# A change to a kernel

A Trainium2 kernel in raw Bass for eight cores. Each change is traced through the code before it is run; then its result is given, and at the end why.

## The inputs

From the reference program:

~~~python
D_MODEL = 1024
BATCH = 1
SEQ = 256
DEPTH = 1
PLE_DIM = 256
MOBA_HEADS = 8
MOBA_HEAD_DIM = 64
MOBA_BLOCK = 256
MOBA_TOPK = 3
MOBA_Q_CHUNK = 32
ROPE_THETA = 500000.0
PARTIAL_ROT = MOBA_HEAD_DIM // 4
MOBA_W = MOBA_HEADS * MOBA_HEAD_DIM
MLA_HEADS = 8
MLA_Q_LORA = 512
MLA_KV_LORA = 256
MLA_NOPE = 64
MLA_ROPE = 32
MLA_V = 64
MLA_QK = MLA_NOPE + MLA_ROPE
MLA_ROPE_THETA = 10000.0
ATTN_Q_BLOCK = 128
PEER_HEADS = 8
PEER_N_KEYS = 128
PEER_N_EXPERTS = PEER_N_KEYS * PEER_N_KEYS
PEER_KEY_DIM = 256
PEER_TOPK = 16
PEER_TOKEN_CHUNK = 128
N_BRANCH = 2
IN_SPLITS = [MOBA_W, 2 * MOBA_W, 3 * MOBA_W, 3 * MOBA_W + MLA_Q_LORA,
             3 * MOBA_W + MLA_Q_LORA + MLA_KV_LORA,
             3 * MOBA_W + MLA_Q_LORA + MLA_KV_LORA + MLA_ROPE,
             3 * MOBA_W + MLA_Q_LORA + MLA_KV_LORA + MLA_ROPE + D_MODEL]
IN_COLS = 3 * MOBA_W + MLA_Q_LORA + MLA_KV_LORA + MLA_ROPE + N_BRANCH * D_MODEL
DEEPNORM_ALPHA = (2.0 * DEPTH) ** 0.25
NEG_INF = -1e30
def setup_inputs(seed: int = 0) -> dict:
    key = jax.random.key(seed)
    ks = jax.random.split(key, 24)
    f32 = jnp.float32
    L, D = DEPTH, D_MODEL
    def nrm(k, shape, scale):
        return jax.random.normal(k, shape, f32) * scale
    return {
        "x": nrm(ks[0], (BATCH, SEQ, D), 1.0),
        "p": nrm(ks[1], (DEPTH, BATCH, SEQ, PLE_DIM), 1.0),
        "w_in": nrm(ks[2], (L, D, IN_COLS), D ** -0.5),
        "b_gates": nrm(ks[3], (L, N_BRANCH, D), 0.02),
        "mla_q_norm": 1.0 + nrm(ks[4], (L, MLA_Q_LORA), 0.02),
        "w_q_up": nrm(ks[5], (L, MLA_Q_LORA, MLA_HEADS * MLA_QK), MLA_Q_LORA ** -0.5),
        "mla_kv_norm": 1.0 + nrm(ks[6], (L, MLA_KV_LORA), 0.02),
        "w_kv_up": nrm(ks[7], (L, MLA_KV_LORA, MLA_HEADS * (MLA_NOPE + MLA_V)), MLA_KV_LORA ** -0.5),
        "w_branch_moba": nrm(ks[8], (L, MOBA_W, D), MOBA_W ** -0.5),
        "w_branch_mla": nrm(ks[9], (L, MLA_HEADS * MLA_V, D), (MLA_HEADS * MLA_V) ** -0.5),
        "w_out": nrm(ks[10], (L, D, D), D ** -0.5 * DEEPNORM_BETA),
        "ln1_g": 1.0 + nrm(ks[11], (L, D), 0.02),
        "ln1_b": nrm(ks[12], (L, D), 0.02),
        "peer_w_q": nrm(ks[13], (L, D, PEER_HEADS * PEER_KEY_DIM), D ** -0.5),
        "peer_sub_keys": nrm(ks[14], (L, PEER_HEADS, 2, PEER_N_KEYS, PEER_KEY_DIM // 2), (PEER_KEY_DIM // 2) ** -0.5),
        "peer_u": nrm(ks[15], (L, PEER_N_EXPERTS, D), D ** -0.5),
        "peer_v": nrm(ks[16], (L, PEER_N_EXPERTS, D), DEEPNORM_BETA),
        "w_ple_proj": nrm(ks[17], (L, PLE_DIM, D), PLE_DIM ** -0.5 * DEEPNORM_BETA),
        "w_ple_gate": nrm(ks[18], (L, D, D), D ** -0.5),
        "b_ple_gate": nrm(ks[19], (L, D), 0.02),
        "ln2_g": 1.0 + nrm(ks[20], (L, D), 0.02),
        "ln2_b": nrm(ks[21], (L, D), 0.02),
    }
def setup_inputs(seed=0):
    import zlib
    import numpy as np
    out = dict(_drawn_inputs(seed))
    spreads = {}
    factors = {'b_gates': 8.0,
     'mla_q_norm': 7.383,
     'mla_kv_norm': 5.68,
     'b_ple_gate': 30.446,
     'ln2_g': 8.792,
     'ln2_b': 8.126}
    for name, (base, spread) in spreads.items():
        noise = np.random.default_rng([zlib.crc32(name.encode()), seed]).standard_normal(out[name].shape)
        drawn = base * np.exp(spread * noise) if base else spread * noise
        out[name] = __import__('jax').numpy.asarray(drawn.astype(out[name].dtype))
    for name, factor in factors.items():
        out[name] = (out[name] * factor).astype(out[name].dtype)
    return out
~~~

## The kernel

This version passes the check below. Parts that the changes do not touch are left out, as marked.

~~~python
from contextlib import ExitStack
import numpy as np
import concourse.bass as bass
from concourse import mybir
CORES = 8
P = 128
D = 1024
T = 256
NT = T // P
KD = D // P
TC = T // CORES
Q = P // TC
DQ = D // Q
KQ = DQ // P
H = 8
DH = 64
ROT = DH // 4
QLORA, KVLORA, ROPE = 512, 256, 32
DQK = DH + ROPE
W = H * DH
Q0, K0, V0, CQ0, CKV0 = 0, W, 2 * W, 3 * W, 3 * W + QLORA
GATE0 = CKV0 + KVLORA + ROPE
CKR = KVLORA + ROPE
KL, KK, KW = QLORA // P, KVLORA // P, W // P
PH, NK, DKH, TK = 8, 128, 128, 16
HP = 2 * PH
HQ = HP // Q
PLE = 256
KP = PLE // P
EXPERTS = NK * NK
GATHERS = PH * TK // Q
SLOTS = 8
LATE = 2
PLE_EARLY = 3
WE = 4
ROUTE_BANKS = ((4, 5, 6), (0, 1, 3))
ALPHA = 2.0 ** 0.25
LN_EPS, RMS_EPS = 1e-5, 1e-6
NEG = -1e30
LOWEST = -3.0e38
F32 = mybir.dt.float32
U32 = mybir.dt.uint32
ALU = mybir.AluOpType
ACT = mybir.ActivationFunctionType
AX_X = mybir.AxisListType.X
C_ID, C_TOK, C_IOTA, C_POS, C_ROPE = 0, P, P + TC, P + TC + TK, P + TC + TK + 1
ROPE_W = 2 * ROT + 2 * ROPE
OWN = NT
C_QN = C_ROPE + (NT + 1) * ROPE_W
C_KVN = C_QN + KL
C_P = C_KVN + KK
C_COLS = C_P + KP * TC
R_GATE, R_LN1, R_PLE, R_LN2 = 0, 2, 4, 5
ROWS = 7
R_POS, R_SEL = ROWS * DQ, ROWS * DQ + T
ROW_CHUNKS = R_SEL // 512
KB = 1024
class Steps:
    def __init__(self, sem):
        self.sem = sem
        self.n = 0
    def done(self, ins):
        ins.then_inc(self.sem, 1)
        self.n += 1
    def wait(self, eng):
        eng.wait_ge(self.sem, self.n)
def memory(nc):
    m = {}
    base = -(-nc.sbuf_base // 32) * 32
    def put(name, shape, off, dt=F32):
        m[name] = nc.alloc_sbuf_tensor_at(name, shape, dt, offset=base + off)
        return off + -(-int(np.prod(shape[1:])) * 4 // 32) * 32
# ... lines 73 to 76 left out
    assert o <= b
    put("w_br", [P, 2, KW, D], a)
    put("pwq1", [P, KD, D], a)
    o = put("w_q", [P, KD, W], b)
    o = put("w_cq", [P, KD, QLORA], o)
    assert o <= c
    put("w_gate1", [P, KD, D], b)
    put("pwq0", [P, KD, D], b)
    o = put("w_q_up", [P, KL, H * DQK], c)
    o = put("w_kv_up", [P, KK, 2 * W], o)
    assert o <= d
    o = put("subk", [P, HP, NK], c)
    put("w_ple_proj", [P, KP, D], o)
    put("w_gate0", [P, KD, D], d)
    put("w_out", [P, KD, D], d)
    put("w_ple_gate", [P, KD, D], d)
    for s in range(SLOTS):
        half = SLOTS // 2
        put(f"uv{s}", [P, 2 * D], (b if s < half else a) + s % half * 2 * D * 4)
    o = put("consts", [P, C_COLS], d + 32 * KB)
    o = put("rows", [P, ROWS, DQ], o)
    o = put("mask", [P, T], o)
    o = put("x_own", [P, DQ], o)
    o = put("select", [P, Q, Q, TC], o)
    o = put("avg", [P, P], o)
# ... lines 102 to 155 left out
    assert t <= o
    o = put("y", [P, 2, P], o)
    o = put("yT", [P, 2, P], o)
    o = put("sig", [P, 2, DQ], o)
    o = put("mergedT", [P, KQ, P], o)
    o = put("z", [P, DQ], o)
    o = put("h", [P, DQ], o)
    o = put("hT", [P, KQ, P], o)
    assert base + o <= nc.sbuf_usable_end, (base + o, nc.sbuf_usable_end)
    return m
PIECES = {"xT": 4, "w_ckv": 4, "rows4": 1, "consts": 1, "w_k": 2, "w_q": 1, "w_v": 2, "w_cq": 1, "w_kv_up": 1, "w_q_up": 1,
          "w_gate0": 1, "w_gate1": 1, "w_br": 2, "w_out": 4, "subk": 1, "pwq0": 4, "pwq1": 4, "w_ple_gate": KD,
          "w_ple_proj": KP}
SIGNALS = (
    "rows_full rows_ready x_own_full x_own_ready ckv_full k_full q_full cq_full cq_mean_full v_full ckvT_full krT_full kT_full qT_full cqT_full qup_full knT_full "
    "vm_full gate_full qmT_full scores_full probsT_full y_full yT_full branch_full mergedT_full mix_full mean_full "
    "var_full hT_full hrep_full pq_full pqT_full sims_full proj_full rT_full logits_full mean2_full var2_full "
    "ckv_squared cq_squared k_copied q_copied cq_copied krT_ready kT_ready qz_ready v_ready knT_ready vm_ready "
    "qm_split sig_ready probs_ready probsT_ready yT_ready mergedT_ready hT_ready hrep_ready pq_ready pqT_ready "
    "ckv_root cq_root std_ready std2_ready centred centred2 gate_exp gelu_ready ple_sig rT_even rT_odd "
    "zeroed consts_made ckv_ready k_roped q_roped ckvT_ready cqT_ready qm_roped nmax_ready gate_biased y_ready merged_ready "
    "mean_part var_part h_ready experts_ready gate_in dot_ready diag_ready r_ready mean2_part var2_part out_ready "
    "late_experts_ready out_written values_done dve_step").split()
def rope(nc, dve, dv, src, dst, tmp, table, heads, rot, done):
    half = rot // 2
    cos = table[:, 0:rot].unsqueeze(1).to_broadcast([P, heads, rot])
    sin = table[:, rot:2 * rot].unsqueeze(1).to_broadcast([P, heads, rot])
    a, b = (tmp[:, i, 0:heads * rot].rearrange("p (h d) -> p h d", d=rot) for i in range(2))
    dv.done(nc.vector.tensor_tensor(a, src, cos, ALU.mult))
    dv.done(nc.vector.tensor_tensor(b[:, :, 0:half], src[:, :, half:rot], sin[:, :, 0:half], ALU.mult))
    dv.done(nc.vector.tensor_tensor(b[:, :, half:rot], src[:, :, 0:half], sin[:, :, half:rot], ALU.mult))
    dv.wait(dve)
    done.done(nc.vector.tensor_tensor(dst, a, b, ALU.add))
    done.wait(dve)
def program(nc, io):
    m = memory(nc)
    ident = m["consts"][:, C_ID:C_ID + P]
    tok = m["consts"][:, C_TOK:C_TOK + TC]
    iota16 = m["consts"][:, C_IOTA:C_IOTA + TK]
    pT = m["consts"][:, C_P:C_P + KP * TC].rearrange("p (k t) -> p k t", k=KP)
    rows, small = m["rows"], m["small"]
    ss, rs = small[:, 0:NT], small[:, NT:2 * NT]
    cq_ss, cq_rs = small[:, 4:5], small[:, 5:6]
    mx, nmx, den, rden = (small[:, 8 + 4 * i:12 + 4 * i] for i in range(4))
    sums, squares, root = (small[:, 32 + 2 * i:34 + 2 * i] for i in range(3))
    r_sum = small[:, 38:39]
    nbest, total, inverse = small[:, 64:66], small[:, 66:68], small[:, 68:70]
    warm, rms_eps, ln_eps = small[:, 70:72], small[:, 72:73], small[:, 73:74]
    with ExitStack() as ctx:
        ps = [ctx.enter_context(nc.psum_tensor(f"bank{b}", [P, 512], F32)) for b in range(8)]
        s = {n: ctx.enter_context(nc.semaphore(n)) for n in SIGNALS}
        loaded = {n: [ctx.enter_context(nc.semaphore(f"{n}_piece{i}_in")) for i in range(count)] for n, count in PIECES.items()}
        v_in = [ctx.enter_context(nc.semaphore(f"late_v{i}_in")) for i in range(LATE)]
        uv_in = [ctx.enter_context(nc.semaphore(f"uv_slot{i}_in")) for i in range(SLOTS)]
        block = ctx.enter_context(nc.Block())
        def tile(bank, c, a, b):
            return ps[bank][c * TC:(c + 1) * TC, a:b]
        def cut(x, c):
            return x[:, c * TC:(c + 1) * TC]
        def arrived(eng, name, k=0):
            steps = m[name].shape[1] // PIECES[name]
            if k % steps == 0:
                eng.wait_ge(loaded[name][k // steps], 16)
        @block.sync
        def _(sp):
            def load(name, pieces=None):
                steps = m[name].shape[1] // PIECES[name]
                for i in range(PIECES[name]) if pieces is None else pieces:
                    k = slice(i * steps, (i + 1) * steps)
                    sp.dma_start(m[name][:, k], io[name][:, k]).then_inc(loaded[name][i], 16)
            for i in range(PIECES["xT"]):
                load("xT", [i])
                load("w_ckv", [i])
            for name in ("rows4", "consts", "w_k", "w_q", "w_cq", "w_v", "w_kv_up", "w_q_up", "w_gate0"):
                load(name)
            sp.wait_ge(s["cq_full"], 1)
            load("w_gate1")
            sp.wait_ge(s["v_full"], 1)
            load("w_br")
            sp.wait_ge(s["gate_full"], 1)
            load("w_out")
            sp.wait_ge(s["gate_full"], 2)
            load("pwq0")
            sp.wait_ge(s["qup_full"], 1)
            sp.wait_ge(s["vm_full"], NT)
            load("subk")
            sp.wait_ge(s["branch_full"], 2)
            load("pwq1")
            sp.wait_ge(s["mix_full"], 1)
            load("w_ple_gate", range(PLE_EARLY))
            sp.wait_ge(s["out_ready"], 1)
            sp.dma_start(io["out"], m["y_out"][:]).then_inc(s["out_written"], 16)
            sp.wait_ge(s["out_written"], 16)
        @block.gpsimd
        def _(pool):
            def gather(dst, table, index, arrived):
                pool.indirect_dma_start(out=dst, out_offset=None, in_=table, in_offset=bass.IndirectOffsetOnAxis(ap=index, axis=0)
                                        ).then_inc(arrived, 16)
            for g in range(GATHERS - LATE):
                if g % TK == 0:
                    pool.wait_ge(s["experts_ready"], g // TK + 1)
                if g >= SLOTS:
                    pool.wait_ge(s["values_done"], g - SLOTS + 1)
                else:
                    pool.wait_ge(s["pq_full"], g // (SLOTS // 2) + 1)
                gather(m[f"uv{g % SLOTS}"][:], io["uv"], m["expert"][:, g:g + 1], uv_in[g % SLOTS])
            halves = io["uv"].rearrange("e (w d) -> (e w) d", w=2)
            pool.wait_ge(s["late_experts_ready"], 1)
            for w in range(2):
                for i in range(LATE):
                    g = GATHERS - LATE + i
                    pool.wait_ge(s["values_done"], g - SLOTS + 1)
                    gather(m[f"uv{g % SLOTS}"][:, w * D:(w + 1) * D], halves, m["half_row"][:, w, i:i + 1],
                           (uv_in[g % SLOTS], v_in[i])[w])
            for k in range(PLE_EARLY, KD):
                pool.dma_start(m["w_ple_gate"][:, k], io["w_ple_gate"][:, k]).then_inc(loaded["w_ple_gate"][k], 16)
            for k in range(KP):
                pool.dma_start(m["w_ple_proj"][:, k], io["w_ple_proj"][:, k]).then_inc(loaded["w_ple_proj"][k], 16)
        @block.tensor
        def _(pe):
            def all_tokens(name, bank, full):
                cols = m[name].shape[2]
                for k in range(KD):
                    arrived(pe, name, k)
                    for n in range(NT):
                        last = nc.tensor.matmul(ps[bank + n][:, 0:cols], m["xT"][:, k, n * P:(n + 1) * P],
                                                m[name][:, k, :], start=(k == 0), stop=(k == KD - 1))
                last.then_inc(full, 1)
            def quartered(bank, at, cols, stationary, name, first=True, part=None):
                w = m[name] if part is None else m[name][:, part]
                if part is not None:
                    arrived(pe, name, part)
                for k in range(w.shape[1]):
                    if part is None:
                        arrived(pe, name, k)
                    for c in range(Q):
                        last = nc.tensor.matmul(tile(bank, c, at, at + cols), stationary(k), w[:, k, c * cols:(c + 1) * cols],
                                                start=(first and k == 0), stop=(k == w.shape[1] - 1))
                return last
            def turn(bank, at, x, width=P):
                return nc.tensor.transpose(ps[bank][0:width, at:at + P], x, ident)
# ... lines 297 to 306 left out
            for i in range(ROW_CHUNKS):
                nc.tensor.matmul(ps[4 + i][:, :], m["rows4"][:, R_SEL:R_SEL + P], m["rows4"][:, i * 512:(i + 1) * 512],
                                 start=True, stop=True).then_inc(s["rows_full"], 1)
            all_tokens("w_k", 2, s["k_full"])
            arrived(pe, "consts")
# ... lines 312 to 323 left out
            last.then_inc(s["krT_full"], 1)
            quartered(6, 0, P, own, "w_q").then_inc(s["q_full"], 1)
            pe.wait_ge(s["x_own_ready"], 1)
            quartered(7, 0, P, own, "w_cq").then_inc(s["cq_full"], 1)
            for n in range(NT):
                pe.wait_ge(s["k_roped"], n + 1)
# ... lines 330 to 338 left out
            pe.wait_ge(s["cq_squared"], 1)
            nc.tensor.matmul(ps[3][:, 0:1], m["avg"][:], cq_ss, start=True, stop=True).then_inc(s["cq_mean_full"], 1)
            arrived(pe, "w_kv_up")
            pe.wait_ge(s["ckvT_ready"], 1)
# ... lines 343 to 381 left out
            for b in range(2):
# ... lines 383 to 386 left out
                last.then_inc(s["probsT_full"], 1)
            quartered(3, 0, DQ, own, "w_gate1").then_inc(s["gate_full"], 1)
            for b, values in enumerate(("v", "vm")):
                pe.wait_ge(s["probsT_ready"], b + 1)
# ... lines 391 to 400 left out
            for b in range(2):
                pe.wait_ge(s["yT_ready"], b + 1)
                quartered(4 + b, 0, DQ, lambda k: cut(m["yT"][:, b, :], k), "w_br", part=b).then_inc(s["branch_full"], 1)
            pe.wait_ge(s["merged_ready"], 1)
            for i in range(KQ):
                last = turn(6, i * P, m["z"][:, i * P:(i + 1) * P])
            last.then_inc(s["mergedT_full"], 1)
            pe.wait_ge(s["mergedT_ready"], 1)
            quartered(7, 0, DQ, of("mergedT"), "w_out").then_inc(s["mix_full"], 1)
            pe.wait_ge(s["mean_part"], 1)
            nc.tensor.matmul(ps[0][:, 0:1], m["avg"][:], sums[:, 0:1], start=True, stop=True).then_inc(s["mean_full"], 1)
            pe.wait_ge(s["var_part"], 1)
            nc.tensor.matmul(ps[0][:, 2:3], m["avg"][:], squares[:, 0:1], start=True, stop=True).then_inc(s["var_full"], 1)
            pe.wait_ge(s["h_ready"], 1)
            for i in range(KQ):
                last = turn(1, i * P, m["h"][:, i * P:(i + 1) * P])
            last.then_inc(s["hT_full"], 1)
            def repeat(c):
                nc.tensor.matmul(ps[(2, 7)[c // 2]][:, c % 2 * DQ:(c % 2 + 1) * DQ], m["select"][:, c].rearrange("p j t -> p (j t)"),
                                 m["h"][:], start=True, stop=True).then_inc(s["hrep_full"], 1)
            repeat(0)
            pe.wait_ge(s["hT_ready"], 1)
            for e, (pq, turned, sims) in enumerate(ROUTE_BANKS):
                quartered(pq, 0, 2 * DKH, of("hT"), f"pwq{e}").then_inc(s["pq_full"], 1)
                pe.wait_ge(s["pq_ready"], e + 1)
                for i in range(2):
# ... lines 427 to 442 left out
            for g in range(GATHERS):
                pe.wait_ge(s["diag_ready"], g + 1)
                if g >= GATHERS - LATE:
                    pe.wait_ge(v_in[g - GATHERS + LATE], 16)
                for c in range(Q):
                    last = nc.tensor.matmul(tile(7, c, 0, DQ), m["w_diag"][:, g % WE, :],
                                            m[f"uv{g % SLOTS}"][:, D + c * DQ:D + (c + 1) * DQ],
                                            start=(g == 0), stop=(g == GATHERS - 1))
                last.then_inc(s["values_done"], 1)
            pe.wait_ge(s["r_ready"], 1)
            for i in range(KQ):
                turn((1, 5)[i], 0, m["r"][:, i * P:(i + 1) * P]).then_inc(s["rT_full"], 1)
            pe.wait_ge(s["rT_even"], 1)
            pe.wait_ge(s["rT_odd"], 1)
            quartered(4, 0, DQ, of("rT"), "w_ple_gate", first=False).then_inc(s["logits_full"], 1)
            quartered(2, 0, DQ, lambda k: pT[:, k, :], "w_ple_proj").then_inc(s["proj_full"], 1)
            nc.tensor.matmul(ps[0][:, 0:1], m["avg"][:], r_sum, start=True, stop=False)
            pe.wait_ge(s["mean2_part"], 1)
            nc.tensor.matmul(ps[0][:, 0:1], m["avg"][:], sums[:, 1:2], start=False, stop=True).then_inc(s["mean2_full"], 1)
            pe.wait_ge(s["var2_part"], 1)
            nc.tensor.matmul(ps[0][:, 2:3], m["avg"][:], squares[:, 1:2], start=True, stop=True).then_inc(s["var2_full"], 1)
        @block.scalar
        def _(act):
            def copy(dst, src):
                return nc.scalar.activation(dst, src, ACT.Copy)
            def spread(i, z, centred, var_part, var_full, std_ready):
                nc.scalar.activation(warm[:, 0:1], ident[:, 0:1], ACT.Sqrt)
                act.wait_ge(centred, 1)
                nc.scalar.activation(m["squared"][:], z, ACT.Square, accum_out=squares[:, i:i + 1]).then_inc(var_part, 1)
                act.wait_ge(var_full, 1)
                nc.scalar.activation(root[:, i:i + 1], ps[0][:, 2:3], ACT.Sqrt, bias=ln_eps).then_inc(std_ready, 1)
            act.wait_ge(s["ckv_full"], 1)
            for n in range(NT):
                nc.scalar.activation(m["sig"][:, n, :], ps[n][:, 0:KVLORA], ACT.Square,
                                     accum_out=ss[:, n:n + 1]).then_inc(s["ckv_squared"], 1)
            act.wait_ge(s["zeroed"], 1)
            act.wait_ge(s["ckv_squared"], NT)
            nc.scalar.activation(rs, ss, ACT.Sqrt, bias=rms_eps, scale=1.0 / KVLORA).then_inc(s["ckv_root"], 1)
            for i in range(ROW_CHUNKS):
                act.wait_ge(s["rows_full"], i + 1)
# ... lines 483 to 493 left out
            act.wait_ge(s["cq_full"], 1)
            nc.scalar.activation(m["z"][:, 0:P], ps[7][:, 0:P], ACT.Square, accum_out=cq_ss).then_inc(s["cq_squared"], 1)
            copy(m["cq"][:], ps[7][:, 0:P]).then_inc(s["cq_copied"], 1)
            for n in range(NT):
# ... lines 498 to 508 left out
            act.wait_ge(s["cq_mean_full"], 1)
            nc.scalar.activation(cq_rs, ps[3][:, 0:1], ACT.Sqrt, bias=rms_eps, scale=float(D) / QLORA).then_inc(s["cq_root"], 1)
            for i in range(2):
                act.wait_ge(s["knT_full"], i + 1)
# ... lines 513 to 521 left out
            for i in range(4):
                act.wait_ge(s["nmax_ready"], i + 1)
                nc.scalar.activation(m["probs"][:, i, :], m["probs"][:, i, :], ACT.Exp, bias=nmx[:, i:i + 1],
                                     accum_out=den[:, i:i + 1]).then_inc(s["probs_ready"], 1)
            for b in range(2):
                act.wait_ge(s["probsT_full"], b + 1)
# ... lines 528 to 548 left out
            for e in range(2):
                last = nc.scalar.activation(m["ex"][:, e, :], m["best"][:, e, :], ACT.Exp, bias=nbest[:, e:e + 1],
                                            accum_out=total[:, e:e + 1])
            last.then_inc(s["gate_exp"], 1)
            for g in range(GATHERS):
                act.wait_ge(s["dot_ready"], g + 1)
                nc.scalar.activation(m["act_gelu"][:, g:g + 1], m["act"][:, g:g + 1], ACT.Gelu).then_inc(s["gelu_ready"], 1)
            nc.scalar.activation(warm[:, 1:2], ident[:, 0:1], ACT.Sigmoid)
            act.wait_ge(s["rT_full"], 1)
            copy(m["rT"][:, 0, :], ps[1][:, 0:P]).then_inc(s["rT_even"], 1)
            act.wait_ge(s["logits_full"], 1)
            nc.scalar.activation(m["ple"][:], ps[4][:, 0:DQ], ACT.Sigmoid).then_inc(s["ple_sig"], 1)
            spread(1, m["z2"][:], s["centred2"], s["var2_part"], s["var2_full"], s["std2_ready"])
        @block.vector
        def _(dve):
            dv = Steps(s["dve_step"])
            ckv_ready, k_roped, q_roped, qm_roped = (Steps(x) for x in (s["ckv_ready"], s["k_roped"], s["q_roped"], s["qm_roped"]))
            def table(which, rot):
                o = C_ROPE + which * ROPE_W + (0 if rot == ROT else 2 * ROT)
                return m["consts"][:, o:o + 2 * rot]
            def scale_and_shift(i, z, gain, std_ready, out, done):
                dv.done(nc.vector.tensor_tensor(out, z, rows[:, gain, :], ALU.mult))
                dve.wait_ge(std_ready, 1)
                dv.done(nc.vector.reciprocal(root[:, i:i + 1], root[:, i:i + 1]))
                dv.wait(dve)
                nc.vector.scalar_tensor_tensor(out=out, in0=out, scalar=root[:, i:i + 1], in1=rows[:, gain + 1, :],
                                               op0=ALU.mult, op1=ALU.add).then_inc(done, 1)
            nc.vector.memset(rms_eps, RMS_EPS)
            nc.vector.memset(ln_eps, LN_EPS)
# ... lines 578 to 582 left out
            nc.vector.tensor_scalar(m["avg"][:].rearrange("p (j t) -> p j t", j=Q), tok.unsqueeze(1).to_broadcast([P, Q, TC]),
                                    1.0 / D, None, ALU.mult)
            dve.wait_ge(s["rows_ready"], ROW_CHUNKS)
            nc.vector.tensor_scalar(m["mask"][:], ps[3 + ROW_CHUNKS][:, R_POS % 512:R_POS % 512 + T],
                                    m["consts"][:, C_POS:C_POS + 1], NEG, ALU.is_gt, ALU.mult).then_inc(s["consts_made"], 1)
            dve.wait_ge(s["ckv_root"], 1)
            dv.done(nc.vector.reciprocal(rs, rs))
            dv.wait(dve)
            for n in range(NT):
                dv.done(nc.vector.tensor_scalar(m["ckv"][:, n, 0:KVLORA], ps[n][:, 0:KVLORA], rs[:, n:n + 1], None, ALU.mult))
# ... lines 593 to 599 left out
            nc.vector.tensor_tensor(m["ckvT"][:], ps[0][:, :].rearrange("p (k t) -> p k t", t=T),
                                    m["consts"][:, C_KVN:C_KVN + KK].unsqueeze(2).to_broadcast([P, KK, T]),
                                    ALU.mult).then_inc(s["ckvT_ready"], 1)
            dve.wait_ge(s["q_copied"], 1)
            x = m["q"][:].rearrange("p (h d) -> p h d", d=DH)[:, :, 0:ROT]
            rope(nc, dve, dv, x, x, m["rope_tmp"], table(OWN, ROT), 2, ROT, q_roped)
            dve.wait_ge(s["cq_root"], 1)
            dv.done(nc.vector.reciprocal(cq_rs, cq_rs))
            dve.wait_ge(s["cqT_full"], 1)
            nc.vector.tensor_tensor(m["cqT"][:].rearrange("p (c t) -> p c t", c=Q),
                                    ps[7][:, P:2 * P].rearrange("p (c t) -> p c t", c=Q),
                                    m["consts"][:, C_QN:C_QN + KL].unsqueeze(2).to_broadcast([P, KL, TC]),
                                    ALU.mult).then_inc(s["cqT_ready"], 1)
            dv.wait(dve)
            dve.wait_ge(s["qup_full"], 1)
            qm_roped.done(nc.vector.tensor_scalar(m["qm"][:], ps[7][:, 2 * P:2 * P + 2 * DQK], cq_rs, None, ALU.mult))
            qm_roped.wait(dve)
            x = m["qm"][:, P:2 * DQK].rearrange("p (e d) -> p e d", e=2)
            rope(nc, dve, dv, x, x, m["rope_tmp"], table(OWN, ROPE), 2, ROPE, qm_roped)
            for i in range(4):
                b, e = divmod(i, 2)
                dve.wait_ge(s["scores_full"], b + 1)
                dv.done(nc.vector.tensor_tensor_reduce(
                    out=m["probs"][:, i, :], in0=ps[4 + b][:, e * T:(e + 1) * T], in1=m["mask"][:],
                    scale=(DH ** -0.5, DQK ** -0.5)[b], scalar=LOWEST, op0=ALU.add, op1=ALU.max, accum_out=mx[:, i:i + 1]))
                dv.wait(dve)
                nc.vector.tensor_scalar(nmx[:, i:i + 1], mx[:, i:i + 1], -1.0, None, ALU.mult).then_inc(s["nmax_ready"], 1)
            dve.wait_ge(s["gate_full"], 1)
            nc.vector.tensor_tensor(m["sig"][:, 0, :], ps[2][:, 0:DQ], rows[:, R_GATE, :], ALU.add).then_inc(s["gate_biased"], 1)
            dve.wait_ge(s["probs_ready"], 4)
            dv.done(nc.vector.reciprocal(rden, den))
            dv.wait(dve)
            for b in range(2):
                dve.wait_ge(s["y_full"], b + 1)
                for e in range(2):
                    i = 2 * b + e
                    nc.vector.tensor_scalar(m["y"][:, b, e * DH:(e + 1) * DH], ps[b][:, e * DH:(e + 1) * DH],
                                            rden[:, i:i + 1], None, ALU.mult).then_inc(s["y_ready"], 1)
            dve.wait_ge(s["gate_full"], 2)
            nc.vector.tensor_tensor(m["sig"][:, 1, :], ps[3][:, 0:DQ], rows[:, R_GATE + 1, :], ALU.add).then_inc(s["gate_biased"], 1)
# ... lines 640 to 652 left out
            def top16(pairs):
                for src, _, vals, _ in pairs:
                    dv.done(nc.vector.max(vals[:, 0:8], src))
                dv.wait(dve)
                for src, rest, vals, idx in pairs:
                    dv.done(nc.vector.match_replace(rest, vals[:, 0:8], src, LOWEST))
                    dv.done(nc.vector.max_index(idx[:, 0:8], vals[:, 0:8], src))
                dv.wait(dve)
                for _, rest, vals, _ in pairs:
                    dv.done(nc.vector.max(vals[:, 8:16], rest))
                dv.wait(dve)
                for _, rest, vals, idx in pairs:
                    dv.done(nc.vector.max_index(idx[:, 8:16], vals[:, 8:16], rest))
                dv.wait(dve)
            for e in range(2):
                dve.wait_ge(s["sims_full"], e + 1)
# ... lines 669 to 673 left out
                dv.done(nc.vector.tensor_tensor(m["cand"][:, e, :].rearrange("p (a b) -> p a b", a=TK),
                                                m["topv"][:, 2 * e, :].unsqueeze(2).to_broadcast(grid),
                                                m["topv"][:, 2 * e + 1, :].unsqueeze(1).to_broadcast(grid), ALU.add))
                dv.wait(dve)
                top16([(m["cand"][:, e, :], m["cand2"][:, e, :], m["best"][:, e, :], m["bpos"][:, e, :])])
                dv.done(nc.vector.tensor_scalar(m["bab"][:, e, 0, :], m["bpos"][:, e, :], 4, None, ALU.logical_shift_right))
                dv.done(nc.vector.tensor_scalar(m["bab"][:, e, 1, :], m["bpos"][:, e, :], TK - 1, None, ALU.bitwise_and))
                dv.wait(dve)
                dv.done(nc.vector.tensor_copy(m["babf"][:, e], m["bab"][:, e]))
                dv.wait(dve)
                eq = m["eq"][:, e]
                dv.done(nc.vector.tensor_tensor(
                    eq, m["babf"][:, e].rearrange("p s k -> p (s k)").unsqueeze(2).to_broadcast([P, 2 * TK, TK]),
                    iota16.unsqueeze(1).to_broadcast([P, 2 * TK, TK]), ALU.is_equal))
                dv.wait(dve)
                eq4 = eq.rearrange("p (s k) a -> p s k a", s=2)
                dv.done(nc.vector.tensor_tensor(eq4, eq4, m["topf"][:, two, :].unsqueeze(2).to_broadcast([P, 2, TK, TK]),
                                                ALU.mult))
                dv.wait(dve)
                dv.done(nc.vector.tensor_reduce(m["key"][:, e].rearrange("p s k -> p (s k)"), eq, AX_X, ALU.add))
                dv.wait(dve)
                nc.vector.scalar_tensor_tensor(out=m["expert"][:, e * TK:(e + 1) * TK], in0=m["key"][:, e, 0, :],
                                               scalar=float(NK), in1=m["key"][:, e, 1, :], op0=ALU.mult,
                                               op1=ALU.add).then_inc(s["experts_ready"], 1)
            last = slice(TK - LATE, TK)
            dv.done(nc.vector.scalar_tensor_tensor(out=m["expert_last"][:], in0=m["key"][:, 1, 0, last], scalar=float(NK),
                                                   in1=m["key"][:, 1, 1, last], op0=ALU.mult, op1=ALU.add))
            dv.wait(dve)
            dv.done(nc.vector.tensor_scalar(m["half_row"][:, 0, :], m["expert_last"][:], 2.0, None, ALU.mult))
            nc.vector.tensor_scalar(m["half_row"][:, 1, :], m["expert_last"][:], 2.0, 1.0, ALU.mult,
                                    ALU.add).then_inc(s["late_experts_ready"], 1)
            nc.vector.tensor_scalar(nbest, m["best"][:, :, 0], -1.0, None, ALU.mult).then_inc(s["gate_in"], 1)
            dve.wait_ge(s["gate_exp"], 1)
            dv.done(nc.vector.reciprocal(inverse, total))
            dv.wait(dve)
            for e in range(2):
                dv.done(nc.vector.tensor_scalar(m["gates"][:, e * TK:(e + 1) * TK], m["ex"][:, e, :], inverse[:, e:e + 1],
                                                None, ALU.mult))
            dv.wait(dve)
            def diagonal(g):
                dve.wait_ge(s["gelu_ready"], g + 1)
                if g >= WE:
                    dve.wait_ge(s["values_done"], g - WE + 1)
                nc.vector.tensor_scalar(m["w_diag"][:, g % WE, :], tok, m["act_gelu"][:, g:g + 1], m["gates"][:, g:g + 1],
                                        ALU.mult, ALU.mult).then_inc(s["diag_ready"], 1)
            dve.wait_ge(s["hrep_ready"], 2)
            for g in range(GATHERS):
                dve.wait_ge(uv_in[g % SLOTS], 16 * (g // SLOTS + 1))
                u = m[f"uv{g % SLOTS}"][:, 0:D]
                nc.vector.scalar_tensor_tensor(out=u, in0=u, scalar=1.0, in1=m["h_rep"][:], op0=ALU.mult, op1=ALU.mult,
                                               accum_out=m["act"][:, g:g + 1]).then_inc(s["dot_ready"], 1)
                if g:
                    diagonal(g - 1)
            diagonal(GATHERS - 1)
            dve.wait_ge(s["values_done"], GATHERS)
            nc.vector.scalar_tensor_tensor(out=m["r"][:], in0=m["h"][:], scalar=ALPHA, in1=ps[7][:, 0:DQ],
                                           op0=ALU.mult, op1=ALU.add, accum_out=r_sum).then_inc(s["r_ready"], 1)
            dve.wait_ge(s["rT_full"], 2)
            nc.vector.tensor_copy(m["rT"][:, 1, :], ps[5][:, 0:P]).then_inc(s["rT_odd"], 1)
            dve.wait_ge(s["proj_full"], 1)
            dve.wait_ge(s["ple_sig"], 1)
            nc.vector.scalar_tensor_tensor(out=m["z2"][:], in0=m["ple"][:], scalar=1.0, in1=ps[2][:, 0:DQ], op0=ALU.mult,
                                           op1=ALU.mult, accum_out=sums[:, 1:2]).then_inc(s["mean2_part"], 1)
            dve.wait_ge(s["mean2_full"], 1)
            nc.vector.scalar_tensor_tensor(out=m["z2"][:], in0=m["z2"][:], scalar=ps[0][:, 0:1], in1=m["r"][:],
                                           op0=ALU.subtract, op1=ALU.add).then_inc(s["centred2"], 1)
            dve.wait_ge(s["centred2"], 1)
            scale_and_shift(1, m["z2"][:], R_LN2, s["std2_ready"], m["y_out"][:], s["out_ready"])
def token_order(core):
    return np.roll(np.arange(T), -core * TC)
def constants(core):
    c = np.zeros((P, C_P), np.float32)
    c[:, C_ID:C_ID + P] = np.eye(P, dtype=np.float32)
    order = token_order(core)
    own = np.tile(order[:TC], Q)
    c[:, C_POS] = own
    c[:, C_TOK:C_TOK + TC] = np.tile(np.eye(TC, dtype=np.float32), (Q, 1))
    c[:, C_IOTA:C_IOTA + TK] = np.arange(TK)
    for n, pos in enumerate([order[:P], order[P:], own]):
        o = C_ROPE + n * ROPE_W
        for rot, theta in ((ROT, 500000.0), (ROPE, 10000.0)):
            inv = np.power(np.float32(theta), -np.arange(0, rot, 2, dtype=np.float32) / np.float32(rot))
            ang = pos.astype(np.float32)[:, None] * inv[None, :].astype(np.float32)
            cos, sin = np.cos(ang), np.sin(ang)
            c[:, o:o + 2 * rot] = np.concatenate([cos, cos, -sin, sin], axis=1)
            o += 2 * rot
    return c
def kernel(**inputs):
    import concourse.bacc as bacc
    from concourse.bass_utils import run_bass_kernel_spmd
    i = {k: np.asarray(v) for k, v in inputs.items()}
    def tall(w):
        return w.reshape(-1, P, w.shape[1]).transpose(1, 0, 2)
    x, w_in = i["x"][0], i["w_in"][0]
    q_up = i["w_q_up"][0].reshape(QLORA, Q, 2, DQK)
    q_up = np.concatenate([q_up[..., :DH].reshape(QLORA, Q, 2 * DH), q_up[..., DH:].reshape(QLORA, Q, 2 * ROPE)], axis=2)
    kv_up = i["w_kv_up"][0].reshape(KVLORA, H, 2, DH).transpose(0, 2, 1, 3)
    pwq = tall(i["peer_w_q"][0]).reshape(P, KD, Q, 2, 2 * DKH)
    row = [i["b_gates"][0][0], i["b_gates"][0][1]] + [i[n][0] for n in ("ln1_g", "ln1_b", "b_ple_gate", "ln2_g", "ln2_b")]
    shared = {
        "w_ckv": tall(w_in[:, CKV0:CKV0 + CKR]),
        "w_k": tall(w_in[:, K0:K0 + W]),
        "w_q": tall(w_in[:, Q0:Q0 + W]),
        "w_cq": tall(w_in[:, CQ0:CQ0 + QLORA]),
        "w_v": tall(w_in[:, V0:V0 + W]),
        "w_gate0": tall(w_in[:, GATE0:GATE0 + D]),
        "w_gate1": tall(w_in[:, GATE0 + D:GATE0 + 2 * D]),
        "w_q_up": tall(q_up.reshape(QLORA, H * DQK)),
        "w_kv_up": tall(kv_up.reshape(KVLORA, 2 * W)),
        "w_br": np.stack([tall(i["w_branch_moba"][0]), tall(i["w_branch_mla"][0])], axis=1),
        "w_out": tall(i["w_out"][0]),
        "pwq0": pwq[:, :, :, 0].reshape(P, KD, D),
        "pwq1": pwq[:, :, :, 1].reshape(P, KD, D),
        "subk": i["peer_sub_keys"][0].reshape(HP, NK, DKH).transpose(2, 0, 1),
        "w_ple_proj": tall(i["w_ple_proj"][0]),
        "w_ple_gate": tall(i["w_ple_gate"][0]),
        "uv": np.concatenate([i["peer_u"][0], i["peer_v"][0]], axis=1),
    }
    rows = np.stack(row).reshape(ROWS, Q, DQ).transpose(1, 0, 2).reshape(Q, ROWS * DQ)
    groups = np.repeat(np.eye(Q, dtype=np.float32), TC, axis=1)
    norms = [i["mla_q_norm"][0].reshape(KL, P).T, i["mla_kv_norm"][0].reshape(KK, P).T]
    shared = {n: np.ascontiguousarray(a) for n, a in shared.items()}
    feeds = []
    for core in range(CORES):
        t = slice(core * TC, (core + 1) * TC)
        const = constants(core)
        const[:, C_QN:C_P] = np.concatenate(norms, axis=1)
        own = {"xT": tall(x[token_order(core)].T),
               "consts": np.concatenate([const, tall(i["p"][0, 0][t].T).reshape(P, KP * TC)], axis=1),
               "rows4": np.concatenate([rows, np.tile(token_order(core).astype(np.float32), (Q, 1)), groups], axis=1)}
# ... lines 804 to 806 left out
    for name, a in feeds[0].items():
        io[name[:-len("_dram")]] = nc.dram_tensor(name, a.shape, mybir.dt.from_np(a.dtype), kind="ExternalInput").ap()
    io["out"] = nc.dram_tensor("out_dram", (P, DQ), F32, kind="ExternalOutput").ap()
# ... lines 810 to 814 left out
~~~

## The check

Each version is built for the chip and then run in the instruction-level simulator with its race detector on. The run must end, and the outputs must be finite and agree with the reference within bounds. A version can fail by a data race, a semaphore race, a deadlock, NaN or inf, wrong values, a read of memory that it has not written, or a refusal by the build. The simulator fills memory that was never written with NaN and refuses most reads of bytes that still belong to an earlier tile. The race detector takes semaphore waits and drains, with what follows from them, as order. Queue order serves between TensorE's matmuls and transposes, except in the row-tile case below; on another engine it does not order a compute instruction's write after an earlier compute instruction's read, whatever the distance. It also counts as data races, when nothing orders them, two engines on one PSUM bank and 32-partition quadrant, reads included; two matmuls from different row tiles of one tiling mode into one bank and quadrant; and two Pool instructions in which different Q7 cores both read or both write the same 16 partitions, the cores being counted from each operand's start partition. A wait on an engine's compute instruction covers its earlier compute instructions. Most reads of SBUF or PSUM bytes last written under another tensor's name are refused, padding included.

## Change 1, to the kernel above

~~~diff
--- before.py
+++ after.py
@@ -33,6 +33,9 @@
 LATE = 2
 PLE_EARLY = 3
 WE = 4
+HALVES = 2
+HC = DQ // HALVES
+PROJ_BANKS = (2, 6)
 ROUTE_BANKS = ((4, 5, 6), (0, 1, 3))
 ALPHA = 2.0 ** 0.25
 LN_EPS, RMS_EPS = 1e-5, 1e-6
@@ -86,7 +89,7 @@
     o = put("w_kv_up", [P, KK, 2 * W], o)
     assert o <= d
     o = put("subk", [P, HP, NK], c)
-    put("w_ple_proj", [P, KP, D], o)
+    put("w_ple_proj", [P, HALVES * KP, Q * HC], o)
     put("w_gate0", [P, KD, D], d)
     put("w_out", [P, KD, D], d)
     put("w_ple_gate", [P, KD, D], d)
@@ -165,14 +168,14 @@
     return m
 PIECES = {"xT": 4, "w_ckv": 4, "rows4": 1, "consts": 1, "w_k": 2, "w_q": 1, "w_v": 2, "w_cq": 1, "w_kv_up": 1, "w_q_up": 1,
           "w_gate0": 1, "w_gate1": 1, "w_br": 2, "w_out": 4, "subk": 1, "pwq0": 4, "pwq1": 4, "w_ple_gate": KD,
-          "w_ple_proj": KP}
+          "w_ple_proj": HALVES * KP}
 SIGNALS = (
     "rows_full rows_ready x_own_full x_own_ready ckv_full k_full q_full cq_full cq_mean_full v_full ckvT_full krT_full kT_full qT_full cqT_full qup_full knT_full "
     "vm_full gate_full qmT_full scores_full probsT_full y_full yT_full branch_full mergedT_full mix_full mean_full "
     "var_full hT_full hrep_full pq_full pqT_full sims_full proj_full rT_full logits_full mean2_full var2_full "
     "ckv_squared cq_squared k_copied q_copied cq_copied krT_ready kT_ready qz_ready v_ready knT_ready vm_ready "
     "qm_split sig_ready probs_ready probsT_ready yT_ready mergedT_ready hT_ready hrep_ready pq_ready pqT_ready "
-    "ckv_root cq_root std_ready std2_ready centred centred2 gate_exp gelu_ready ple_sig rT_even rT_odd "
+    "ckv_root cq_root std_ready std2_ready centred bias2_ready gate_exp gelu_ready ple_sig rT_even rT_odd "
     "zeroed consts_made ckv_ready k_roped q_roped ckvT_ready cqT_ready qm_roped nmax_ready gate_biased y_ready merged_ready "
     "mean_part var_part h_ready experts_ready gate_in dot_ready diag_ready r_ready mean2_part var2_part out_ready "
     "late_experts_ready out_written values_done dve_step").split()
@@ -198,7 +201,7 @@
     cq_ss, cq_rs = small[:, 4:5], small[:, 5:6]
     mx, nmx, den, rden = (small[:, 8 + 4 * i:12 + 4 * i] for i in range(4))
     sums, squares, root = (small[:, 32 + 2 * i:34 + 2 * i] for i in range(3))
-    r_sum = small[:, 38:39]
+    sums2, squares2, mean_neg, var_bias = small[:, 74:76], small[:, 76:78], small[:, 78:79], small[:, 79:80]
     nbest, total, inverse = small[:, 64:66], small[:, 66:68], small[:, 68:70]
     warm, rms_eps, ln_eps = small[:, 70:72], small[:, 72:73], small[:, 73:74]
     with ExitStack() as ctx:
@@ -269,7 +272,7 @@
                            (uv_in[g % SLOTS], v_in[i])[w])
             for k in range(PLE_EARLY, KD):
                 pool.dma_start(m["w_ple_gate"][:, k], io["w_ple_gate"][:, k]).then_inc(loaded["w_ple_gate"][k], 16)
-            for k in range(KP):
+            for k in range(HALVES * KP):
                 pool.dma_start(m["w_ple_proj"][:, k], io["w_ple_proj"][:, k]).then_inc(loaded["w_ple_proj"][k], 16)
         @block.tensor
         def _(pe):
@@ -455,12 +458,22 @@
             pe.wait_ge(s["rT_even"], 1)
             pe.wait_ge(s["rT_odd"], 1)
             quartered(4, 0, DQ, of("rT"), "w_ple_gate", first=False).then_inc(s["logits_full"], 1)
-            quartered(2, 0, DQ, lambda k: pT[:, k, :], "w_ple_proj").then_inc(s["proj_full"], 1)
-            nc.tensor.matmul(ps[0][:, 0:1], m["avg"][:], r_sum, start=True, stop=False)
-            pe.wait_ge(s["mean2_part"], 1)
-            nc.tensor.matmul(ps[0][:, 0:1], m["avg"][:], sums[:, 1:2], start=False, stop=True).then_inc(s["mean2_full"], 1)
-            pe.wait_ge(s["var2_part"], 1)
-            nc.tensor.matmul(ps[0][:, 2:3], m["avg"][:], squares[:, 1:2], start=True, stop=True).then_inc(s["var2_full"], 1)
+            for i in range(HALVES):
+                for k in range(KP):
+                    arrived(pe, "w_ple_proj", i * KP + k)
+                    for c in range(Q):
+                        last = nc.tensor.matmul(tile(PROJ_BANKS[i], c, 0, HC), pT[:, k, :],
+                                                m["w_ple_proj"][:, i * KP + k, c * HC:(c + 1) * HC],
+                                                start=(k == 0), stop=(k == KP - 1))
+                last.then_inc(s["proj_full"], 1)
+            for i in range(HALVES):
+                pe.wait_ge(s["mean2_part"], i + 1)
+                last = nc.tensor.matmul(ps[0][:, 0:1], m["avg"][:], sums2[:, i:i + 1], start=(i == 0), stop=(i == HALVES - 1))
+            last.then_inc(s["mean2_full"], 1)
+            for i in range(HALVES):
+                pe.wait_ge(s["var2_part"], i + 1)
+                last = nc.tensor.matmul(ps[3][:, 0:1], m["avg"][:], squares2[:, i:i + 1], start=(i == 0), stop=(i == HALVES - 1))
+            last.then_inc(s["var2_full"], 1)
         @block.scalar
         def _(act):
             def copy(dst, src):
@@ -558,7 +571,15 @@
             copy(m["rT"][:, 0, :], ps[1][:, 0:P]).then_inc(s["rT_even"], 1)
             act.wait_ge(s["logits_full"], 1)
             nc.scalar.activation(m["ple"][:], ps[4][:, 0:DQ], ACT.Sigmoid).then_inc(s["ple_sig"], 1)
-            spread(1, m["z2"][:], s["centred2"], s["var2_part"], s["var2_full"], s["std2_ready"])
+            nc.scalar.activation(warm[:, 0:1], ident[:, 0:1], ACT.Sqrt)
+            for i in range(HALVES):
+                half = slice(i * HC, (i + 1) * HC)
+                act.wait_ge(s["mean2_part"], i + 1)
+                nc.scalar.activation(m["squared"][:, half], m["z2"][:, half], ACT.Square,
+                                     accum_out=squares2[:, i:i + 1]).then_inc(s["var2_part"], 1)
+            act.wait_ge(s["bias2_ready"], 1)
+            act.wait_ge(s["var2_full"], 1)
+            nc.scalar.activation(root[:, 1:2], ps[3][:, 0:1], ACT.Sqrt, bias=var_bias).then_inc(s["std2_ready"], 1)
         @block.vector
         def _(dve):
             dv = Steps(s["dve_step"])
@@ -727,18 +748,31 @@
             diagonal(GATHERS - 1)
             dve.wait_ge(s["values_done"], GATHERS)
             nc.vector.scalar_tensor_tensor(out=m["r"][:], in0=m["h"][:], scalar=ALPHA, in1=ps[7][:, 0:DQ],
-                                           op0=ALU.mult, op1=ALU.add, accum_out=r_sum).then_inc(s["r_ready"], 1)
+                                           op0=ALU.mult, op1=ALU.add).then_inc(s["r_ready"], 1)
             dve.wait_ge(s["rT_full"], 2)
             nc.vector.tensor_copy(m["rT"][:, 1, :], ps[5][:, 0:P]).then_inc(s["rT_odd"], 1)
-            dve.wait_ge(s["proj_full"], 1)
             dve.wait_ge(s["ple_sig"], 1)
-            nc.vector.scalar_tensor_tensor(out=m["z2"][:], in0=m["ple"][:], scalar=1.0, in1=ps[2][:, 0:DQ], op0=ALU.mult,
-                                           op1=ALU.mult, accum_out=sums[:, 1:2]).then_inc(s["mean2_part"], 1)
+            dve.wait_ge(s["r_ready"], 1)
+            for i in range(HALVES):
+                half = slice(i * HC, (i + 1) * HC)
+                dve.wait_ge(s["proj_full"], i + 1)
+                dv.done(nc.vector.tensor_tensor(m["z2"][:, half], m["ple"][:, half], ps[PROJ_BANKS[i]][:, 0:HC], ALU.mult))
+                dv.wait(dve)
+                nc.vector.scalar_tensor_tensor(out=m["z2"][:, half], in0=m["z2"][:, half], scalar=1.0, in1=m["r"][:, half],
+                                               op0=ALU.mult, op1=ALU.add, accum_out=sums2[:, i:i + 1]).then_inc(s["mean2_part"], 1)
             dve.wait_ge(s["mean2_full"], 1)
-            nc.vector.scalar_tensor_tensor(out=m["z2"][:], in0=m["z2"][:], scalar=ps[0][:, 0:1], in1=m["r"][:],
-                                           op0=ALU.subtract, op1=ALU.add).then_inc(s["centred2"], 1)
-            dve.wait_ge(s["centred2"], 1)
-            scale_and_shift(1, m["z2"][:], R_LN2, s["std2_ready"], m["y_out"][:], s["out_ready"])
+            dv.done(nc.vector.tensor_scalar(mean_neg, ps[0][:, 0:1], -1.0, None, ALU.mult))
+            dv.wait(dve)
+            nc.vector.scalar_tensor_tensor(out=var_bias, in0=ps[0][:, 0:1], scalar=mean_neg, in1=ln_eps, op0=ALU.mult,
+                                           op1=ALU.add).then_inc(s["bias2_ready"], 1)
+            dve.wait_ge(s["mean2_part"], HALVES)
+            dv.done(nc.vector.scalar_tensor_tensor(out=m["y_out"][:], in0=m["z2"][:], scalar=ps[0][:, 0:1], in1=rows[:, R_LN2, :],
+                                                   op0=ALU.subtract, op1=ALU.mult))
+            dve.wait_ge(s["std2_ready"], 1)
+            dv.done(nc.vector.reciprocal(root[:, 1:2], root[:, 1:2]))
+            dv.wait(dve)
+            nc.vector.scalar_tensor_tensor(out=m["y_out"][:], in0=m["y_out"][:], scalar=root[:, 1:2], in1=rows[:, R_LN2 + 1, :],
+                                           op0=ALU.mult, op1=ALU.add).then_inc(s["out_ready"], 1)
 def token_order(core):
     return np.roll(np.arange(T), -core * TC)
 def constants(core):
@@ -769,6 +803,7 @@
     q_up = np.concatenate([q_up[..., :DH].reshape(QLORA, Q, 2 * DH), q_up[..., DH:].reshape(QLORA, Q, 2 * ROPE)], axis=2)
     kv_up = i["w_kv_up"][0].reshape(KVLORA, H, 2, DH).transpose(0, 2, 1, 3)
     pwq = tall(i["peer_w_q"][0]).reshape(P, KD, Q, 2, 2 * DKH)
+    ple_proj = tall(i["w_ple_proj"][0]).reshape(P, KP, Q, HALVES, HC).transpose(0, 3, 1, 2, 4)
     row = [i["b_gates"][0][0], i["b_gates"][0][1]] + [i[n][0] for n in ("ln1_g", "ln1_b", "b_ple_gate", "ln2_g", "ln2_b")]
     shared = {
         "w_ckv": tall(w_in[:, CKV0:CKV0 + CKR]),
@@ -785,7 +820,7 @@
         "pwq0": pwq[:, :, :, 0].reshape(P, KD, D),
         "pwq1": pwq[:, :, :, 1].reshape(P, KD, D),
         "subk": i["peer_sub_keys"][0].reshape(HP, NK, DKH).transpose(2, 0, 1),
-        "w_ple_proj": tall(i["w_ple_proj"][0]),
+        "w_ple_proj": ple_proj.reshape(P, HALVES * KP, Q * HC),
         "w_ple_gate": tall(i["w_ple_gate"][0]),
         "uv": np.concatenate([i["peer_u"][0], i["peer_v"][0]], axis=1),
     }
~~~

### Trace

1. The hunks, in order.
 - New constants: `HALVES = 2`, `HC = 128`, `PROJ_BANKS = (2, 6)`.
 - `w_ple_proj` becomes `[P, 4, 512]` and has 4 pieces.
 - Semaphore `centred2` goes and `bias2_ready` comes.
 - `r_sum` goes. `sums2`, `squares2`, `mean_neg` and `var_bias` take `small` columns 74 to 79.
 - The Pool loop loads 4 pieces.
 - TensorE projects into banks 2 and 6, sums means in bank 0 and squares in bank 3.
 - ScalarE squares each half uncentred, then takes the root with `bias=var_bias`.
 - VectorE forms `z2` by halves, then the bias and the output.
 - The host reorders the projection weights.

2. Shapes and layout. TC = 32, Q = 4, DQ = 256 and KP = 2. The old tile holds 2·1024 = 2048 elements per partition and the new one 4·512 = 2048, so nothing after `subk` moves. The host reshapes to (P, k, c, i, j) and transposes to (P, i, k, c, j). Row `i * KP + k`, columns `c * HC:(c + 1) * HC`, therefore holds original columns c·256 + i·128 + j. For i=1, k=1, c=3 that is row 3, columns 384:512, the original 896:1024. It goes to partitions 96:128 of bank 6, and VectorE puts it in `z2` columns 128:256. That matches the quartered layout.

3. Loads. `arrived` gets steps = 4 // 4 = 1, so each k from 0 to 3 waits for its own semaphore at 16. The Pool loop issues pieces 0 to 3, one increment of 16 each. No semaphore is shared. The total is 98 signals, 47 pieces and 10 others, or 155 of the 256 that the Trainium skill's overview gives.

4. Does `first` or start behave in banks 2 and 6? Each column tile c starts at k=0 and stops at k=1, and its zero region is one quadrant of the bank. The Trainium skill's PSUM page confines `first_mm` to the bank and the quadrants written, so tile 1's start leaves tile 0's bits alone. All contraction operands span 128 partitions, so there is only one row tile.

5. Who last read bank 6? `ROUTE_BANKS[0]` uses it for similarities, which VectorE reads after `sims_full`. TensorE later waits for `diag_ready` up to 32, incremented by VectorE long after that read. The earlier `mergedT` use ends at `mergedT_ready`. Bank 3 is similarities for e=1, closed by the same waits. Bank 2 held a repeat of `h`; VectorE passed `hrep_ready` 2 before its dot products, so TensorE inherits that order. Lines 427 to 442 are left out, so any other use there is not judged.

6. Can two engines meet in one bank at the tail? VectorE reads bank 2 after `proj_full` 1 while TensorE may be writing bank 6: different banks. It reads bank 6 after `proj_full` 2. ScalarE reads bank 4 after `logits_full`, and TensorE does not return there. TensorE writes bank 0 only after `mean2_part`; VectorE reads it after `mean2_full`. The variance matmuls, formerly in bank 0, now go to bank 3, so they do not collide with VectorE's reads of bank 0. ScalarE reads bank 3 after `var2_full`, and VectorE touches bank 3 no more.

7. VectorE's half loop. At i=0 it waits for `ple_sig`, `r_ready` 1 and `proj_full` 1. `tensor_tensor` writes `z2[:, 0:128]`, `dv.wait` passes on its increment, and the in-place `scalar_tensor_tensor` adds `r` and writes `sums2[:, 0:1]`. At i=1 the same happens in columns 128:256. `dv.done` raises the Python count with each increment, so the thresholds stay in step. Each instruction has at most one PSUM tensor input.

8. ScalarE reads `z2` half 0 after `mean2_part` 1. Does VectorE still write it? Its later writes are in half 1 only, and everything after is a read, with `y_out` as output. ScalarE's half 1 waits for 2. `squares2` columns are distinct, and TensorE waits for `var2_part` 1 and 2 before reading them. Both counters have one incrementing engine.

9. `squared` is now written after `mean2_part` 1, while VectorE may still read `ple` and `r` in half 1. Before the change the write followed `centred2`, after the last reads of both. Would an overlap of `squared` with `r` or `ple` in SBUF matter? It would, but the placements are left out (memory), and the diff leaves the lines it does not show unchanged. No printed line puts them together. `y_out` was already written beside `squared` and `z2` traffic, so its position gives no new concern of that kind; `r` and `ple` are finished by `mean2_part` 2.

10. For the second norm `ln_eps` used to be read by ScalarE; now VectorE reads its own memset as `in1`. Is that read ordered? Many `dv.wait(dve)` passes lie between, and a wait on a later VectorE instruction covers the memset. `mean_neg` is written with `dv.done` and waited for before it is a pointer scalar. `var_bias` reaches ScalarE through `bias2_ready` 1.

11. Arithmetic. `avg` carries 1/D and sums the four quarters of each token. `ps[0]` is the mean of projection·sigmoid + r; the former `r_sum` term is now inside `sums2`. `ps[3]` is E[z²], `var_bias` is mean·(−mean) + 1e-5, so the root sees variance plus epsilon. The output is (z − mean)·gain, then ·1/std + shift. The mean is small beside the spread, as r is a layer-norm output times ALPHA plus an expert term, so fp32 cancellation should be mild.

12. Output dependencies: the first `y_out` write uses `dv.done`; `reciprocal` follows `std2_ready`; one `dv.wait` covers both before the last operation. No wait cycle: `mean2_part` 2 leads to `mean2_full` and `bias2_ready`, and independently to `var2_part` 2 and `var2_full`, then `std2_ready`.

13. `small[:, 74:80]`: is the tile that wide? Its `put` is left out (memory). The printed names end at column 74, so no printed name overlaps the new ones. The width cannot be settled here.

14. Weighing. No printed line gives a fault. What is left are the unseen width of `small`, an unseen overlay of `squared` and any other use of the banks in the left-out lines. The riskiest new access is ScalarE's early read of `z2` half 0, closed by `act.wait_ge(s["mean2_part"], i + 1)` and the disjoint halves. A pass is expected.

Verdict before the run: it passes the check (chance of passing: 85 in 100).

### Result

The version passed the check. It also gave the right result on a Trainium2 chip.

## Why change 1 passed

A near version failed with a data race:

~~~text
PsumBankConflict: PSUM bank conflict (core 0): DVE READ(bank2) and the earlier PE WRITE(bank2) both use PSUM bank 2, partitions 0-31, and nothing orders them: the earlier instruction is PE instruction #635 and engine DVE is only synchronized with PE instructions through #634.
Prior Instruction I-1095 :  PE Matmult wait:S[w_ple_proj_piece2_in]>=16 out=[dt.float32@bank2_set+128:[[512, 32], [1, 128]]] in=[dt.float32@w_ple_proj_61_set+1024:[[2048, 128], [1, 128]], dt.float32@consts_73_set+471:[[535, 128], [1, 32]]] start_tensor_calc=True stop_tensor_calc=False tile_size=(128, 32) tile_position=(0, 0) 
[cut]
~~~

From that version to this one:

~~~diff
--- before.py
+++ after.py
@@ -36,4 +36,5 @@
 HALVES = 2
 HC = DQ // HALVES
+PROJ_BANKS = (2, 6)
 ROUTE_BANKS = ((4, 5, 6), (0, 1, 3))
 ALPHA = 2.0 ** 0.25
@@ -462,5 +463,5 @@
                     arrived(pe, "w_ple_proj", i * KP + k)
                     for c in range(Q):
-                        last = nc.tensor.matmul(tile(2, c, i * HC, (i + 1) * HC), pT[:, k, :],
+                        last = nc.tensor.matmul(tile(PROJ_BANKS[i], c, 0, HC), pT[:, k, :],
                                                 m["w_ple_proj"][:, i * KP + k, c * HC:(c + 1) * HC],
                                                 start=(k == 0), stop=(k == KP - 1))
@@ -756,5 +757,5 @@
                 half = slice(i * HC, (i + 1) * HC)
                 dve.wait_ge(s["proj_full"], i + 1)
-                dv.done(nc.vector.tensor_tensor(m["z2"][:, half], m["ple"][:, half], ps[2][:, half], ALU.mult))
+                dv.done(nc.vector.tensor_tensor(m["z2"][:, half], m["ple"][:, half], ps[PROJ_BANKS[i]][:, 0:HC], ALU.mult))
                 dv.wait(dve)
                 nc.vector.scalar_tensor_tensor(out=m["z2"][:, half], in0=m["z2"][:, half], scalar=1.0, in1=m["r"][:, half],
~~~

The tightest place is the projection by halves. VectorE multiplies half 0 after `dve.wait_ge(s["proj_full"], i + 1)` with i=0, while TensorE goes straight on to the i=1 matmuls without waiting for VectorE. `tile(PROJ_BANKS[i], c, 0, HC)` and `ps[PROJ_BANKS[i]][:, 0:HC]` put the halves in banks 2 and 6, so the read and the later writes use different banks.

The near version used `tile(2, c, i * HC, (i + 1) * HC)` and `ps[2][:, half]`. Its message shows this overlap. PE instruction #635, waiting for `w_ple_proj_piece2_in`, is the first matmul of half 1 and writes `bank2_set+128`. VectorE is synchronized only through #634, likely the last matmul of half 0. The columns are disjoint, but the bank and partitions 0-31 are shared.

The rule is in the check and in the Trainium skill's PSUM page: two engines on one bank and quadrant must be ordered, whatever the columns. On a chip that page reports `PSUM_COLLISION` and wrong reads when the accesses coincide; the near version there is not run.

The variance path holds too. ScalarE squares only finished halves, after `act.wait_ge(s["mean2_part"], i + 1)`, and the variance sum has bank 3 while VectorE reads the mean in bank 0.

The trace in hindsight. The forecast was right. Step 6 decided it: half 0 is read in bank 2 while TensorE may be writing bank 6. Steps 4 and 8 support it, with column tiles in separate quadrants and disjoint halves of `z2`. The counts hold: 98 signals, 47 pieces and 10 others make 155. Steps 5, 9 and 13 met left-out lines: earlier users of the banks, the placement of `squared`, and the width of `small`. The pass settles in the simulator that these raise no race or bounds fault. Step 11's small mean was a guess; the right values in both runs show that the cancellation stays within bounds for the inputs tested.

To carry over. When a PSUM result is split so that one engine reads the first part while TensorE writes the next, check that the parts lie in different banks or quadrants; disjoint columns of one bank are not enough.
